# A change to a kernel

A Trainium2 kernel in raw Bass. Each change is traced through the code before it is run; then its result is given, and at the end why.

## The inputs

From the reference program:

~~~python
D_MODEL = 1024
BATCH = 1
SEQ = 256
DEPTH = 1
MEM_LEN = 256
ROPE_THETA = 500000.0
EPS = 1e-6
NEG = -1e30
Q_BLOCK = 128
N_BRANCH = 3
BRANCH_WIDTH = 512
A_HEADS = 8
A_HEAD_DIM = 64
A_ROT = A_HEAD_DIM // 4
IDX_HEADS = 8
IDX_DIM = 64
IDX_ROT = IDX_DIM // 4
TOPK_MAX = 256
B_HEADS = 8
B_NOPE = 64
B_ROPE = 32
B_VDIM = 64
B_QK = B_NOPE + B_ROPE
B_Q_RANK = 384
B_KV_RANK = 256
M_HEADS = 4
M_HEAD_DIM = 128
SPLITS = (
    A_HEADS * A_HEAD_DIM,
    A_HEADS * A_HEAD_DIM,
    A_HEADS * A_HEAD_DIM,
    IDX_HEADS * IDX_DIM,
    IDX_DIM,
    IDX_HEADS,
    BRANCH_WIDTH,
    B_Q_RANK,
    B_KV_RANK,
    B_ROPE,
    BRANCH_WIDTH,
    M_HEADS * M_HEAD_DIM,
    BRANCH_WIDTH,
    N_BRANCH * D_MODEL,
)
D_IN = (4 * A_HEADS * A_HEAD_DIM + IDX_DIM + IDX_HEADS + BRANCH_WIDTH
        + B_Q_RANK + B_KV_RANK + B_ROPE + BRANCH_WIDTH
        + M_HEADS * M_HEAD_DIM + BRANCH_WIDTH + N_BRANCH * D_MODEL)
CHUNK = 64
DA_HEADS = 4
DA_QK_DIM = D_MODEL // 16
def setup_inputs(seed=0):
    out = dict(first_inputs(seed))
    for name, value in second_inputs(seed + 1).items():
        if name != "x":
            out[name + "_2"] = value
    return out
def setup_inputs(seed=0):
    import zlib
    import numpy as np
    out = dict(_drawn_inputs(seed))
    spreads = {}
    factors = {'g_qn_a': 4.446,
     'g_kn_a': 7.616,
     'g_cq': 5.809,
     'g_ckv': 5.054,
     'g_qn_b': 5.232,
     'g_kn_b': 5.168,
     'g_mem': 8.0,
     'g_qn_m': 6.777,
     'g_kn_m': 7.871,
     'da_out_norm_2': 2.77,
     'norm_cross_2': 8.0,
     'norm_mem_2': 4.029,
     'cross_q_norm_2': 8.0,
     'cross_k_norm_2': 5.317,
     'b_group_2': 28.64,
     'b_expert_2': 29.377,
     'gla_out_norm_2': 4.15,
     'norm_ffn_2': 8.0}
    for name, (base, spread) in spreads.items():
        noise = np.random.default_rng([zlib.crc32(name.encode()), seed]).standard_normal(out[name].shape)
        drawn = base * np.exp(spread * noise) if base else spread * noise
        out[name] = __import__('jax').numpy.asarray(drawn.astype(out[name].dtype))
    for name, factor in factors.items():
        out[name] = (out[name] * factor).astype(out[name].dtype)
    return out
~~~

## The kernel

This version passes the check below. Parts that the changes do not touch are left out, as marked.

~~~python
import math
from contextlib import ExitStack
import numpy as np
import concourse.bass as bass
from concourse import mybir
F32 = mybir.dt.float32
I32 = mybir.dt.int32
BF16 = mybir.dt.bfloat16
U32 = mybir.dt.uint32
ALU = mybir.AluOpType
ACT = mybir.ActivationFunctionType
AX_X = mybir.AxisListType.X
P = 128
D = 1024
S = 256
TT = S // P
KD = D // P
EPS = 1e-6
NEG = -1e30
TAKEN = -3e38
# ... lines 21 to 23 left out
N_EXPERTS = 32
# ... lines 25 to 27 left out
GROUP = 4
CAP = 128 // GROUP
GROUPS = N_EXPERTS // GROUP
LAM_INIT = 0.8 - 0.6 * math.exp(0.0)
RSQRT_SEED = float(0x5F3759DF)
SLOT = KD * 512
RING = 4
# ... lines 35 to 41 stand in the diff
    with ctx:
        def sb(name, cols, dt=F32, parts=P):
            return ctx.enter_context(nc.sbuf_tensor(name, [parts, cols], dt))
        def sem(name):
            return ctx.enter_context(nc.semaphore(name))
# ... lines 47 to 49 left out
        ZT = BIG1[:, 0:3072]
        PT = BIG1[:, 3072:4096]
        X = BIG1[:, 4096:6144]
# ... lines 53 to 56 left out
        XT = BIG2[:, 3328:5376]
        R1 = sb("R1", TT * D)
        R2 = sb("R2", KD * S)
        R4 = sb("R4", 1536)
        R5 = sb("R5", 4096)
        SQE = sb("SQE", SLOT)
        ident = sb("ident", P)
# ... lines 64 to 74 stand in the diff
        GB = sb("GB", GB_N)
        pos_i = sb("pos_i", TT, I32)
        trig = PJ[:, 7936:8128]
        iota_i = trig[:, 0:64].bitcast(I32)
# ... lines 79 to 85 stand in the diff
        GR = EX[0:GC_N, 512:640]
        ROT = PT[:, 0:512]
# ... lines 88 to 90 left out
        RS = sb("RS", 32)
        SMALL = sb("SMALL", 80)
        FLAG = sb("FLAG", 1, I32)
        slots = [ring[:, i * SLOT:(i + 1) * SLOT] for i in range(RING)] + [PJ[:, 0:SLOT], PJ[:, SLOT:2 * SLOT]]
        def v2(t, n=D):
            return t[:, 0:TT * n].rearrange("p (t n) -> p t n", t=TT)
        def kt(ap, k):
            return ap.rearrange("p (k s) -> p k s", k=k)
        X3, R1v, R3v = v2(X), v2(R1), v2(R3)
        ZTv = v2(ZT)
        XT3, R2T = kt(XT[:, :], KD), kt(R2[:, :], KD)
# ... lines 102 to 109 left out
        KT4 = kt(R5[:, 2048:3072], 4)
        KIT = R5[:, 2048:2304]
# ... lines 112 to 118 stand in the diff
        KEN = PJ[:, 6656:7680].rearrange("p (c n d) -> p c n d", c=2, n=4)
        ATT = R5[:, 3072:4096].rearrange("p (t h q) -> p t h q", t=TT, h=4)
# ... lines 121 to 134 left out
        def rt(c, *dims):
            n = int(np.prod(dims))
            ap = RT[:, c:c + n]
# ... lines 138 to 149 stand in the diff
        M_pick, M_gpick = (R3[:, 768 + i * 256:1024 + i * 256].rearrange("p (t n) -> p t n", t=TT) for i in range(2))
        spare = [R5[:, :], SQE[:, :], BIG2[:, 1280:5376], BIG1[:, 2048:6144]]
        OUT = v2(R1)
        ACC = [ctx.enter_context(nc.psum_tensor(f"ACC{i}", [P, 1024], F32)) for i in range(2)]
        AUX = [ctx.enter_context(nc.psum_tensor(f"AUX{i}", [P, 512], F32)) for i in range(4)]
# ... lines 155 to 161 left out
        consts_ready = sem("consts_ready")
# ... lines 163 to 169 left out
        rows_squared = sem("rows_squared")
        mem_scaled = sem("mem_scaled")
        rows_normed = sem("rows_normed")
# ... lines 173 to 187 left out
        decay_a = sem("decay_a")
        decay_e = sem("decay_e")
# ... lines 190 to 204 stand in the diff
        moe_input = sem("moe_input")
        moe_gate = sem("moe_gate")
# ... lines 207 to 228 left out
        router_landed = sem("router_landed")
# ... lines 230 to 281 left out
        def slot_of(name):
            c = chunk_at[name]
            width = chunks[c][1]
            k = SLOT // width
            return slots[c % RING][:, 0:k * width].rearrange("p (k n) -> p k n", k=k)
        acc_no, aux_no, aux_uses, last_job = {}, {}, [0] * 4, {}
        def wait_full(eng, key):
            if key in acc_no:
                n = acc_no[key]
                eng.wait_ge(acc_full[n % 2], n // 2 + 1)
                return ACC[n % 2]
            b, n = aux_no[key]
            eng.wait_ge(aux_full[b], n + 1)
            return AUX[b]
        def wait_drained(eng, key):
            if key in acc_no:
                n = acc_no[key]
                eng.wait_ge(acc_free[n % 2], n // 2 + 1)
            else:
                b, n = aux_no[key]
                eng.wait_ge(aux_free[b], n + 1)
        def free_sem(key):
            return acc_free[acc_no[key] % 2] if key in acc_no else aux_free[aux_no[key][0]]
# ... lines 305 to 312 left out
        first_unit, n_units = {}, 0
# ... lines 314 to 322 left out
        jobs = {}
        for t in range(TT):
# ... lines 325 to 334 left out
            jobs["km", t] = [R1v[:, t, 128 * j:128 * j + 128] for j in range(4)]
            jobs["dq", t] = [DQ[:, t, 128 * j:128 * j + 128] for j in range(4)]
# ... lines 337 to 343 stand in the diff
        for t in range(TT):
            jobs["mix", t, 0] = [MIXA[:, t, 128 * j:128 * j + 128] for j in range(4)]
            jobs["mix", t, 1] = [MIXG[:, t, 128 * j:128 * j + 128] for j in range(4)]
# ... lines 347 to 358 stand in the diff
                  (GF[:, :], A["norm_ffn_2"][0].rearrange("(p k) -> p k", k=KD))]
# ... lines 360 to 368 left out
        def _(pe):
            def acc(key):
                n = len(acc_no)
                acc_no[key] = n
                if n >= 2:
                    pe.wait_ge(acc_free[n % 2], n // 2)
                return ACC[n % 2], acc_full[n % 2]
            def aux(b, key):
                n = aux_uses[b]
                aux_uses[b] += 1
                aux_no[key] = (b, n)
                if n:
                    pe.wait_ge(aux_free[b], n)
                return AUX[b], aux_full[b]
            def wait_chunk(name):
                c = chunk_at[name]
                pe.wait_ge(slot_landed[c % RING], landed_value[c])
            def project(name, lhs, k=KD, a=0, width=512, key=None, between=None):
                wait_chunk(name)
                bank, full = acc(key or name)
# ... lines 389 to 427 left out
            def turn(b, key):
                bank, full = aux(b, key)
                for j, src in enumerate(jobs[key]):
                    mm = nc.tensor.transpose(bank[0:src.shape[1], j * P:(j + 1) * P], src, ident[:, :])
                mm.then_inc(full, 1)
            def turn_rows(name, n, tiles=range(TT), spread=2):
                for t in tiles:
                    pe.wait_ge(rows_normed, 2 * n + t + 1)
                    for g in range(2):
                        turn(spread * t + g, (name, t, g))
            def wait_turned(name, tiles=range(TT)):
                for t in tiles:
                    for g in range(2):
                        wait_drained(pe, (name, t, g))
# ... lines 442 to 662 left out
            for t in range(TT):
                bank, full = aux(3, ("gla", t))
                for h in range(4):
# ... lines 666 to 668 left out
                    for c in range(2):
                        if 2 * t + c:
                            mm = nc.tensor.matmul(bank[64 * c:64 * c + 64, h * P:(h + 1) * P],
                                                  QLZ[:, h, t * P + 64 * c:t * P + 64 * c + 64],
                                                  ST[:, 2 * t + c - 1, h // 2, :], start=False, stop=(c == 1),
                                                  skip_group_check=True)
# ... lines 675 to 710 left out
            for t in range(TT):
                for g in range(2):
                    turn(2 * t + g, ("xk", t, g))
# ... lines 714 to 770 stand in the diff
                return stream[n % STREAM]
# ... lines 772 to 792 stand in the diff
                mm.then_inc(moe_turned, 1)
# ... lines 794 to 798 left out
                w = [kt(wait_weights(g, 2, e), 4) for e in range(GROUP)]
# ... lines 800 to 806 left out
                for h in range(2):
                    pe.wait_ge(moe_out[h], g + 1)
                    for t in range(TT):
                        nc.tensor.matmul(ACC[t][:, h * 512:(h + 1) * 512], M_place[:, t * P:(t + 1) * P],
                                         M_o[:, h * 512:(h + 1) * 512], start=False, stop=False, skip_group_check=True)
# ... lines 812 to 823 stand in the diff
                with pe.Fori(0, N_EXPERTS) as e:
                    for s in range(3):
                        pe.wait_ge(all_landed[s], e * 16 + 16)
                    for t in range(TT):
# ... lines 828 to 839 left out
                        for k in range(4):
                            for h in range(2):
                                mm = nc.tensor.matmul(ACC[t][:, h * 512:(h + 1) * 512], M_hidt[:, k, :],
                                                      all_down[:, k, h * 512:(h + 1) * 512], start=False, stop=False,
                                                      skip_group_check=True)
# ... lines 845 to 851 stand in the diff
        def _(sp):
            sp.dma_start(R1v, rows(A["mem"])).then_inc(mem_landed, 16)
            for dst, src in gains:
                sp.dma_start(dst, src).then_inc(gains_landed, 16)
            for c, (name, width, parts) in enumerate(chunks):
                if c >= RING:
                    wait_full(sp, last_job[chunks[c - RING][0]])
                for first, src in parts:
                    k, n = src.shape[1], src.shape[2]
                    dst = slot_of(name)[:, 0:k, first:first + n]
                    sp.dma_start(dst, src).then_inc(slot_landed[c % RING], 16)
                if c == 0:
                    sp.dma_start(X3, rows(A["x"])).then_inc(x_landed, 16)
                if c == RING - 1:
                    for dst, src in small:
                        sp.dma_start(dst, src, allow_slow_non_contiguous=dst.dtype == I32).then_inc(small_landed, 16)
                if name == "wout0":
                    wait_full(sp, ("merged", 1, 1))
                    wait_full(sp, ("merged", 1, 0))
# ... lines 871 to 878 stand in the diff
                        n = load_no(g, kind, e)
                        if n in (2, 3):
                            wait_full(sp, last_job[f"wcq{n - 2}"])
                        elif n == 4:
# ... lines 883 to 891 stand in the diff
                        sp.dma_start(stream[n % STREAM], w[g * GROUP + e].rearrange("(p k) n -> p (k n)", p=P)).then_inc(
                            moe_landed[n % STREAM], 16)
            sp.wait_ge(flag_ready, 1)
            fullest = sp.value_load(FLAG[0:1, 0:1])
            with sp.If(fullest > CAP):
                sp.wait_ge(moe_down, GROUPS)
                for w, dst, landed in ((WG, all_gates[0], 0), (WU, all_gates[1], 1), (WD, all_down, 2)):
                    sp.dma_start(dst, w[0].rearrange("(p k) n -> p k n", p=P)).then_inc(all_landed[landed], 16)
# ... lines 900 to 911 left out
        def _(pool):
            steps = [0]
            def link(ins):
                steps[0] += 1
                ins.then_inc(pool_steps, 1)
                pool.wait_ge(pool_steps, steps[0])
# ... lines 918 to 920 left out
            g.memset(past[:, :], 1.0)
# ... lines 922 to 928 stand in the diff
            g.tensor_copy(iota[:, :], iota_i[:, :])
            g.affine_select(out=ident[:, :], in_=ident[:, :], compare_op=ALU.not_equal, fill=1.0, base=0,
# ... lines 931 to 935 left out
            g.affine_select(out=future[:, :], in_=future[:, :], compare_op=ALU.is_gt, fill=0.0, base=0,
                            pattern=[[-1, P]], channel_multiplier=1)
# ... lines 938 to 946 stand in the diff
                tab = [trig[:, c + 16 * t:c + 16 * t + 16].rearrange("p (d s) -> p d s", s=step)[:, :, 0]
                       .unsqueeze(1).unsqueeze(1).broadcast_to([P, groups, 2, half]) for c in (160, 128)]
# ... lines 949 to 986 left out
            g.memset(causal[0:64, 192:256], NEG).then_inc(pads_cleared, 1)
# ... lines 988 to 991 left out
            pool.wait_ge(decay_e, 1)
# ... lines 993 to 998 stand in the diff
            steps = [0]
            def link(ins):
                steps[0] += 1
                ins.then_inc(act_steps, 1)
                act.wait_ge(act_steps, steps[0])
            def square_rows(n, src, junk, ready, tiles=range(TT)):
                for r in ready:
                    wait_drained(act, r) if r in acc_no else act.wait_ge(*r)
                for t in tiles:
                    last = a_.activation(junk[:, t, :], src[:, t, :], ACT.Square, scale=D ** -0.5,
                                         accum_out=SMALL[:, 64 + t:65 + t])
                last.then_inc(rows_squared, 1)
# ... lines 1011 to 1023 left out
            def drain_turned(key, dst, n, rows_=P):
                t = key[1]
                drain(key, [(dst[0:rows_, :, t * P:(t + 1) * P],
                             lambda b: b[0:rows_, 0:n * P].rearrange("p (k q) -> p k q", k=n))])
# ... lines 1028 to 1199 left out
            for t in range(TT):
# ... lines 1201 to 1205 left out
                if t:
                    for k in range(TT):
                        for h in range(2):
                            drain_turned(("xk", k, h), CK8[:, 4 * h:4 * h + 4, :], 4)
# ... lines 1210 to 1217 stand in the diff
                act.wait_ge(moe_gate, g + 1)
                a_.activation(M_gated, AUX[2][:, :], ACT.Tanh, scale=0.5).then_inc(moe_tanh, 1)
                act.wait_ge(moe_picks_turned, g + 1)
                a_.activation(M_place, AUX[3][:, 0:256], ACT.Copy).then_inc(moe_picks_t, 1)
                act.wait_ge(moe_down, g + 1)
                for h in range(2):
                    a_.activation(M_o[:, h * 512:(h + 1) * 512], AUX[2 + h][:, :], ACT.Copy).then_inc(moe_out[h], 1)
            act.wait_ge(flag_ready, 1)
            fullest = act.value_load(FLAG[0:1, 0:1])
            with act.If(fullest > CAP):
                with act.Fori(0, N_EXPERTS * TT) as u:
                    act.wait_ge(all_gate, u + 1)
                    a_.activation(M_gated, AUX[0][:, :], ACT.Tanh, scale=0.5).then_inc(all_tanh, 1)
            act.wait_ge(y_done, 1)
            a_.activation(OUT[:, 1, :], ACC[1][:, :], ACT.Copy).then_inc(out_ready2, 1)
        @block.vector
        def _(dve):
            v = nc.vector
            steps = [0]
            def link(ins):
# ... lines 1238 to 1244 stand in the diff
                seed = v.tensor_scalar(y.bitcast(I32), NWI[:, 0:n], -1.0, RSQRT_SEED, ALU.mult, ALU.add)
                if n > 1:
                    link(seed)
                if n == 1:
                    link(v.tensor_scalar(a, x, -0.5, None, ALU.mult))
                for k in range(3):
                    if n == 1:
                        link(v.scalar_tensor_tensor(out=b, in0=y, scalar=y, in1=a, op0=ALU.mult, op1=ALU.mult))
# ... lines 1253 to 1260 stand in the diff
                for t in range(TT):
                    v.tensor_scalar(dst[:, t, :], src[:, t, :], RS[:, t:t + 1], None, ALU.mult).then_inc(rows_normed, 1)
            def norm_tile(t, src, dst, squared):
                dve.wait_ge(rows_squared, squared)
                rsqrt(1, SMALL[:, 64 + t:65 + t])
                v.tensor_scalar(dst[:, t, :], src[:, t, :], RS[:, 0:1], None, ALU.mult).then_inc(rows_normed, 1)
            def drain_rows(name, dst, gain, tiles=range(TT), table=GC):
                for t in tiles:
                    for h in range(2):
                        key = (name, t, h)
                        bank = wait_full(dve, key)
                        v.tensor_tensor(dst[:, 4 * h:4 * h + 4, t * P:(t + 1) * P],
                                        bank[:, :].rearrange("p (k q) -> p k q", k=4),
                                        table[:, gain + 4 * h:gain + 4 * h + 4].unsqueeze(2).broadcast_to([P, 4, P]),
                                        ALU.mult).then_inc(free_sem(key), 1)
# ... lines 1276 to 1293 left out
            def hv(ap, h):
                return ap.rearrange("p (h w) -> p h w", h=h)
# ... lines 1296 to 1309 left out
                ins.then_inc(free_sem(("S", u)), 1)
# ... lines 1311 to 1326 left out
                free = free_sem(("O", u))
# ... lines 1328 to 1582 left out
            def apply_cross(T, gain, drained=None):
                def go():
                    if drained:
                        wait_drained(dve, drained)
                    for h in range(T.shape[1] // 256):
                        head = T[:, 256 * h:256 * h + 256]
# ... lines 1589 to 1593 left out
            def add_tile(key, t):
                bank = wait_full(dve, (key, t))
                v.tensor_tensor(X3[:, t, :], bank[:, :], X3[:, t, :], ALU.add).then_inc(free_sem((key, t)), 1)
                wait_drained(dve, (key, t))
            for t in range(TT):
                add_tile("wo", t)
                norm_tile(t, X3, ZTv, 6 + t)
                drain_rows("x2", XT3, GC_CROSS, [t])
            for t in range(TT):
                for h in range(2):
# ... lines 1604 to 1677 stand in the diff
                picks(M_gpick, 0, g)
# ... lines 1679 to 1741 left out
~~~

## The check

Each version is built for the chip and then run in the instruction-level simulator with its race detector on. The run must end, and the outputs must be finite and agree with the reference within bounds. A version can fail by a data race, a semaphore race, a deadlock, NaN or inf, wrong values, a read of memory that it has not written, or a refusal by the build. The simulator fills memory that was never written with NaN and refuses most reads of bytes that still belong to an earlier tile.

## Change 1, to the kernel above

~~~diff
--- before.py
+++ after.py
@@ -35,7 +35,7 @@
 STREAM = 10
 IN_QA, IN_KI, IN_ZA, IN_CQ, IN_CKV, IN_ZB, IN_QM, IN_ZM, IN_GATES = 0, 2048, 2120, 2632, 3016, 3304, 3816, 4328, 4840
 PJ_QA, PJ_KA, PJ_VA, PJ_QI, PJ_KI, PJ_WI, PJ_CKV, PJ_KR, PJ_CQ, PJ_QM, PJ_W = 0, 512, 1024, 1536, 2048, 2112, 2120, 2376, 2408, 2792, 3304
-GC_NORM, GC_MEM, GC_MIX, GC_CROSS, GC_MEM2, GC_CQ, GC_CKV, GC_GATEB, GC_N = 0, 8, 16, 24, 32, 40, 43, 45, 47
+GC_NORM, GC_MEM, GC_MIX, GC_CROSS, GC_MEM2, GC_CQ, GC_CKV, GC_GATEB, GC_FFN, GC_N = 0, 8, 16, 24, 32, 40, 43, 45, 47, 55
 GB_A, GB_B, GB_M, GB_DA, GB_DAO, GB_GLAO, GB_X, GB_ROUTE, GB_LAM, GB_N = 0, 128, 320, 576, 704, 832, 960, 1472, 1508, 1764
 def two_block_layer(nc, A, out):
     ctx = ExitStack()
@@ -64,11 +64,11 @@
         causal = sb("causal", S)
         past = sb("past", P)
         future = sb("future", P)
-        before = sb("before", P)
+        before = sb("before", P, BF16)
+        ones_h = sb("ones_h", P, BF16)
+        zeros_h = sb("zeros_h", P, BF16)
         ones = sb("ones", P)
-        zeros = sb("zeros", P)
         iota = sb("iota", 64)
-        pref = sb("pref", 16)
         freq = sb("freq", 16)
         GC = sb("GC", GC_N)
         GF = sb("GF", KD)
@@ -79,7 +79,7 @@
         GW = PJ[0:16, 7680:7936]
         GRT = R4[0:16, 0:S]
         WR = R4[:, 0:KD * 36]
-        RT = R4[:, 512:1056]
+        RT = R4[:, 512:1184]
         SQ = SQE[:, 0:2048]
         SME = SQE[:, 2048:4096]
         SM, EX = SME[:, 0:1024], SME[:, 1024:2048]
@@ -112,7 +112,6 @@
         QBT, KBT = kt(R5[:, 0:2048], 8), kt(R5[:, 2048:4096], 8)
         QMT, KMT = kt(R5[:, 0:1024], 4), kt(R5[:, 1024:2048], 4)
         IX3, SEL3 = v2(IX, S), v2(SEL, S)
-        R_sel = RT[:, 0:64].rearrange("p (t n) -> p t n", t=TT)
         DQ, DK, DV, GV, GG = (PJ[:, i * 1024:(i + 1) * 1024].rearrange("p (t n) -> p t n", t=TT) for i in range(5))
         KNZ, KPZ, QLZ = (kt(ZT[:, i * 1024:(i + 1) * 1024], 4) for i in range(3))
         QP, QN, KE = (kt(PJ[:, 5120 + i * 512:5632 + i * 512], 2) for i in range(3))
@@ -138,12 +137,14 @@
             if len(dims) == 2:
                 return ap.rearrange("p (t n) -> p t n", t=dims[0])
             return ap.rearrange("p (t g j) -> p t g j", t=dims[0], g=dims[1]) if len(dims) == 3 else ap
-        R_log, R_m, R_m1, R_m2 = rt(64, TT, 36), rt(136, TT), rt(138, TT), rt(140, TT)
-        R_w4, R_gs, R_w8, R_el = rt(144, TT, 4), rt(152, TT, 4), rt(160, TT, 8), rt(176, TT, 8)
-        R_s1, R_s2, R_big = rt(192, TT, 8), rt(208, TT, 8), rt(224, TT, 4, 8)
-        R_dif, R_dif4, R_dif2 = RT[:, 288:298], rt(288, TT, 4), rt(296, TT)
-        R_exp, R_exp4, R_exp2 = RT[:, 300:310], rt(300, TT, 4), rt(308, TT)
-        R_gate, R_rank, R_over = rt(320, TT, 34), rt(400, TT, 34), rt(480, TT, 32)
+        R_log, R_left, R_open = rt(0, TT, 40), rt(80, TT, 8), rt(96, TT, 4)
+        R_top, R_first, R_two = rt(104, TT, 8), rt(120, TT, 8), rt(136, TT, 8)
+        R_le, R_rest, R_rank = rt(152, TT, 32), rt(216, TT, 32), rt(280, TT, 32)
+        R_dif, R_exp = rt(344, TT, 37), rt(418, TT, 37)
+        R_den, R_full = rt(492, TT), rt(494, 1)
+        R_gate, R_over = rt(496, TT, 32), rt(560, TT, 32)
+        SELH = rt(624, TT, 16).bitcast(BF16)
+        R_rs = SMALL[:, 76:78]
         M_xt = kt(R1[:, 0:1024], KD)
         M_o, M_gated, M_hid = R2[:, 0:1024], R2[:, 1024:1536], R2[:, 1536:2048]
         M_hidt, M_place = kt(R3[:, 0:512], 4), R3[:, 512:768]
@@ -190,15 +191,19 @@
         gla_products = sem("gla_products")
         gla_padded = sem("gla_padded")
         mix_ready = sem("mix_ready")
-        route_work = sem("route_work")
+        router_scaled = sem("router_scaled")
         route_exp = sem("route_exp")
+        rows_out = sem("rows_out")
+        x3_squared = sem("x3_squared")
+        x3_scale = sem("x3_scale")
+        rows_scaled = sem("rows_scaled")
+        x3_summed = sem("x3_summed")
         route_ready = sem("route_ready")
-        rank_ready = sem("rank_ready")
         flag_ready = sem("flag_ready")
         dve_steps = sem("dve_steps")
         act_steps = sem("act_steps")
         pool_steps = sem("pool_steps")
-        x_in_sum = sem("x_in_sum")
+        x3_done = sem("x3_done")
         moe_landed = [sem(f"moe_landed{i}") for i in range(STREAM)]
         moe_picks = sem("moe_picks")
         moe_gathered = sem("moe_gathered")
@@ -337,7 +342,7 @@
             jobs["dk", t] = [DK[:, t, 128 * j:128 * j + 128] for j in range(4)]
             for g in range(2):
                 for name, view in (("mem", R1v), ("x0", ZTv), ("merged", R1v), ("mem2", R3v), ("x1", ZTv),
-                                   ("x2", ZTv), ("x3", ZTv), ("xq", v2(R2)), ("xk", R1v)):
+                                   ("x2", ZTv), ("x3", X3), ("all", ZTv), ("xq", v2(R2)), ("xk", R1v)):
                     jobs[name, t, g] = [view[:, t, 512 * g + 128 * j:512 * g + 128 * j + 128] for j in range(4)]
         MIXA = R4[:, 0:1024].rearrange("p (t n) -> p t n", t=TT)
         MIXG = GG
@@ -347,12 +352,12 @@
         gains = [(GR[r:r + n, :], A[name][0].rearrange("(k p) -> k p", p=P)) for name, r, n in (
             ("g_norm", GC_NORM, 8), ("g_mem", GC_MEM, 8), ("norm_mix_2", GC_MIX, 8), ("norm_cross_2", GC_CROSS, 8),
             ("norm_mem_2", GC_MEM2, 8), ("g_cq", GC_CQ, 3), ("g_ckv", GC_CKV, 2),
-            ("gla_gate_b_2", GC_GATEB, 2))]
+            ("gla_gate_b_2", GC_GATEB, 2), ("norm_ffn_2", GC_FFN, 8))]
         small = [(GB[:, c:c + n], A[name][0:1, :].broadcast_to([P, n])) for name, c, n in (
             ("g_qn_a", GB_A, 64), ("g_kn_a", GB_A + 64, 64), ("g_qn_b", GB_B, 96), ("g_kn_b", GB_B + 96, 96),
             ("g_qn_m", GB_M, 128), ("g_kn_m", GB_M + 128, 128), ("da_q_norm_2", GB_DA, 64), ("da_k_norm_2", GB_DA + 64, 64),
             ("da_out_norm_2", GB_DAO, 128), ("gla_out_norm_2", GB_GLAO, 128), ("cross_q_norm_2", GB_X, 256),
-            ("cross_k_norm_2", GB_X + 256, 256), ("b_group_2", GB_ROUTE, 4), ("b_expert_2", GB_ROUTE + 4, 32),
+            ("cross_k_norm_2", GB_X + 256, 256), ("b_expert_2", GB_ROUTE, 32), ("b_group_2", GB_ROUTE + 32, 4),
             ("lambda_q1_2", GB_LAM, 64), ("lambda_k1_2", GB_LAM + 64, 64), ("lambda_q2_2", GB_LAM + 128, 64),
             ("lambda_k2_2", GB_LAM + 192, 64))]
         small += [(pos_i[:, :], A["positions"][0].rearrange("(t p) -> p t", p=P)), (GW[:, :], A["gla_gate_w_2"][0]),
@@ -714,57 +719,90 @@
             turn_queries(1)
             wait_turned("xq")
             wait_turned("xk")
-            attend("C", 0, 4)
-            for t in range(TT):
-                bank, full = acc(("wco", t))
-                for head in range(4):
-                    if t == 0:
-                        if head < 3:
-                            attend("C", 4 + head, 5 + head)
-                        wait_drained(pe, ("O", first_unit["C"] + head))
-                    elif head == 2:
-                        turn_rows("x3", 4, [0])
-                    for h in range(2):
-                        wait_chunk(f"wco{h}")
-                        for i in (2 * head, 2 * head + 1):
-                            mm = nc.tensor.matmul(bank[:, h * 512:(h + 1) * 512], XT3[:, i, t * P:(t + 1) * P],
-                                                  slot_of(f"wco{h}")[:, i, :], start=(i == 0), stop=(i == KD - 1),
-                                                  skip_group_check=True)
+            def start_sum(t):
+                for h in range(2):
+                    wait_drained(pe, ("wcq", t, h))
+                for h in range(2):
+                    nc.tensor.matmul(ACC[t][:, h * 512:(h + 1) * 512], ident[:, :], X3[:, t, h * 512:(h + 1) * 512],
+                                     start=True, stop=False, skip_group_check=True)
+            WR3 = WR[:, :].rearrange("p (k n) -> p k n", k=KD)
+            def add_wco(t, h, ks):
+                wait_chunk(f"wco{h}")
+                for i in ks:
+                    mm = nc.tensor.matmul(ACC[t][:, h * 512:(h + 1) * 512], XT3[:, i, t * P:(t + 1) * P],
+                                          slot_of(f"wco{h}")[:, i, :], start=False, stop=False, skip_group_check=True)
+                return mm
+            def turn_x3(b, t, h):
+                pe.wait_ge(rows_out, 2 * t + h + 1)
+                turn(b, ("x3", t, h))
+            def score_experts(t):
+                bank, full = aux(3, ("router", t))
+                for i in range(KD):
+                    if i % 4 == 0:
+                        wait_drained(pe, ("x3", t, i // 4))
+                    mm = nc.tensor.matmul(bank[:, 0:36], R2T[:, i, t * P:(t + 1) * P], WR3[:, i, :],
+                                          start=(i == 0), stop=(i == KD - 1))
                 mm.then_inc(full, 1)
-            for h in range(2):
-                last_job[f"wco{h}"] = ("wco", 1)
-            pe.wait_ge(router_landed, 32)
-            bank, full = aux(2, "router")
-            WR3 = WR[:, :].rearrange("p (k n) -> p k n", k=KD)
-            def start_sum(t):
-                wait_drained(pe, ("wco", t))
-                for h in range(2):
-                    mm = nc.tensor.matmul(ACC[t][:, h * 512:(h + 1) * 512], ident[:, :], X3[:, t, h * 512:(h + 1) * 512],
-                                          start=True, stop=False, skip_group_check=True)
-                return mm
-            for t in range(TT):
+            def count_before(t):
+                pe.wait_ge(route_ready, t + 1)
+                bank, full = aux(3, ("ranks", t))
+                mm = nc.tensor.matmul(bank[:, 0:32], before[:, :], SELH[:, t, :], start=True, stop=(t == 0))
                 if t:
-                    start_sum(0)
-                    turn_rows("x3", 4, [1], spread=0)
-                wait_turned("x3", [t])
-                for i in range(KD):
-                    mm = nc.tensor.matmul(bank[:, 36 * t:36 * t + 36], XT3[:, i, t * P:(t + 1) * P], WR3[:, i, :],
-                                          start=(i == 0), stop=(i == KD - 1))
-            mm.then_inc(full, 1)
-            start_sum(1).then_inc(x_in_sum, 1)
-            pe.wait_ge(route_ready, 1)
-            bank, full = aux(1, "ranks")
-            nc.tensor.matmul(bank[:, 0:32], before[:, :], R_sel[:, 0, :], start=True, stop=True)
-            nc.tensor.matmul(bank[:, 32:64], before[:, :], R_sel[:, 1, :], start=True, stop=False)
-            nc.tensor.matmul(bank[:, 32:64], ones[:, :], R_sel[:, 0, :], start=False, stop=True)
-            nc.tensor.matmul(bank[:, 64:96], ones[:, :], R_sel[:, 0, :], start=True, stop=False)
-            nc.tensor.matmul(bank[:, 64:96], ones[:, :], R_sel[:, 1, :], start=False, stop=True).then_inc(full, 1)
-            def gather():
+                    mm = nc.tensor.matmul(bank[:, 0:32], ones_h[:, :], SELH[:, 0, :], start=False, stop=True)
+                mm.then_inc(full, 1)
+            def clear_rows(h):
+                wait_drained(pe, ("x3", 0, h))
+                nc.tensor.matmul(AUX[h][:, :], zeros_h[:, :], ones_h[:, :].unsqueeze(1).broadcast_to([P, 4, P]),
+                                 start=True, stop=False, skip_group_check=True)
+            def gather(t):
+                for k in range(KD):
+                    mm = nc.tensor.matmul(AUX[k // 4][:, (k % 4) * P:(k % 4 + 1) * P], ZTv[:, t, k * P:(k + 1) * P],
+                                          M_pick[:, t, :], start=False, stop=(t == TT - 1), skip_group_check=True)
+                    if t and k % 4 == 3:
+                        mm.then_inc(moe_gathered, 1)
+            def gather_next(g):
                 for k in range(KD):
                     for t in range(TT):
                         mm = nc.tensor.matmul(AUX[k // 4][:, (k % 4) * P:(k % 4 + 1) * P], ZTv[:, t, k * P:(k + 1) * P],
                                               M_pick[:, t, :], start=(t == 0), stop=(t == TT - 1))
-                mm.then_inc(moe_gathered, 1)
+                    if k % 4 == 3:
+                        mm.then_inc(moe_gathered, 1)
+            start_sum(0)
+            attend("C", 0, 2)
+            start_sum(1)
+            attend("C", 2, 4)
+            for head in range(4):
+                if head < 3:
+                    attend("C", 4 + head, 5 + head)
+                wait_drained(pe, ("O", first_unit["C"] + head))
+                for h in range(2):
+                    mm = add_wco(0, h, (2 * head, 2 * head + 1))
+            mm.then_inc(x3_done, 1)
+            add_wco(1, 0, range(0, 4))
+            turn_x3(0, 0, 0)
+            turn_x3(1, 0, 1)
+            add_wco(1, 0, range(4, KD)).then_inc(x3_done, 1)
+            pe.wait_ge(router_scaled, 1)
+            score_experts(0)
+            clear_rows(0)
+            clear_rows(1)
+            add_wco(1, 1, range(0, 4))
+            turn_x3(2, 1, 0)
+            add_wco(1, 1, range(4, KD)).then_inc(x3_done, 1)
+            count_before(0)
+            turn_x3(2, 1, 1)
+            score_experts(1)
+            pe.wait_ge(moe_picks, 1)
+            pe.wait_ge(rows_scaled, 1)
+            gather(0)
+            count_before(1)
+            pe.wait_ge(rows_scaled, 2)
+            pe.wait_ge(moe_picks, 2)
+            gather(1)
+            wait_drained(pe, ("ranks", 1))
+            bank, full = aux(3, "totals")
+            nc.tensor.matmul(bank[:, 0:32], ones_h[:, :], SELH[:, 0, :], start=True, stop=False)
+            nc.tensor.matmul(bank[:, 0:32], ones_h[:, :], SELH[:, 1, :], start=False, stop=True).then_inc(full, 1)
             def wait_weights(g, kind, e):
                 n = load_no(g, kind, e)
                 pe.wait_ge(moe_landed[n % STREAM], 16 * (n // STREAM + 1))
@@ -772,21 +810,20 @@
             def expert_rows(bank, g, kind, done):
                 w = [kt(wait_weights(g, kind, e), KD) for e in range(GROUP)]
                 for k in range(KD):
+                    if k % 4 == 0:
+                        pe.wait_ge(moe_input, 2 * g + k // 4 + 1)
                     for e in range(GROUP):
                         r = slice(CAP * e, CAP * e + CAP)
                         mm = nc.tensor.matmul(bank[r, :], M_xt[:, k, r], w[e][:, k, :], start=(k == 0), stop=(k == KD - 1))
                 mm.then_inc(done, 1)
-            pe.wait_ge(moe_picks, 1)
-            wait_drained(pe, "router")
-            wait_drained(pe, "ranks")
-            gather()
             for g in range(GROUPS):
-                pe.wait_ge(moe_input, g + 1)
                 expert_rows(AUX[2], g, 0, moe_gate)
+                if g == 0:
+                    wait_drained(pe, "totals")
                 expert_rows(AUX[3], g, 1, moe_up)
                 if g + 1 < GROUPS:
-                    pe.wait_ge(moe_picks, g + 2)
-                    gather()
+                    pe.wait_ge(moe_picks, g + 3)
+                    gather_next(g + 1)
                 pe.wait_ge(moe_hidden, g + 1)
                 for j in range(4):
                     mm = nc.tensor.transpose(AUX[2][:, j * P:(j + 1) * P], M_hid[:, j * P:(j + 1) * P], ident[:, :])
@@ -812,12 +849,12 @@
             pe.wait_ge(flag_ready, 1)
             fullest = pe.value_load(FLAG[0:1, 0:1])
             with pe.If(fullest > CAP):
-                pe.wait_ge(moe_input, GROUPS)
+                pe.wait_ge(moe_input, 2 * GROUPS)
                 for h in range(2):
                     pe.wait_ge(moe_out[h], GROUPS)
                 for t in range(TT):
                     for g in range(2):
-                        for j, src in enumerate(jobs["x3", t, g]):
+                        for j, src in enumerate(jobs["all", t, g]):
                             mm = nc.tensor.transpose(AUX[2 * t + g][:, j * P:(j + 1) * P], src, ident[:, :])
                 mm.then_inc(all_rows_turned, 1)
                 pe.wait_ge(all_input, 1)
@@ -845,7 +882,7 @@
                         mm.then_inc(all_added, 1)
             for t in range(TT):
                 for h in range(2):
-                    mm = nc.tensor.matmul(ACC[t][:, h * 512:(h + 1) * 512], zeros[:, 0:64].bitcast(BF16),
+                    mm = nc.tensor.matmul(ACC[t][:, h * 512:(h + 1) * 512], zeros_h[:, :],
                                           causal[:, :].bitcast(BF16), start=False, stop=True, skip_group_check=True)
             mm.then_inc(y_done, 1)
         @block.sync
@@ -871,8 +908,8 @@
                     sp.dma_start(R1v, rows(A["mem_2"])).then_inc(mem2_landed, 16)
             wait_full(sp, ("mix", 1, 1))
             wait_full(sp, ("mix", 1, 0))
-            for name, a, b in (("w_group_2", 0, 4), ("w_expert_2", 4, 36)):
-                sp.dma_start(kt(WR, KD)[:, :, a:b], A[name][0].rearrange("(p k) n -> p k n", k=KD)).then_inc(router_landed, 16)
+            for name, a, b in (("w_group_2", 32, 36), ("w_expert_2", 0, 32)):
+                sp.dma_start(kt(WR, KD)[:, :, a:b], A[name][0].rearrange("(k p) n -> p k n", p=P)).then_inc(router_landed, 16)
             for g in range(GROUPS):
                 for kind, w in enumerate((WG, WU, WD)):
                     for e in range(GROUP):
@@ -883,9 +920,10 @@
                             wait_full(sp, ("S", first_unit["C"] + 3))
                             wait_full(sp, ("T", first_unit["C"] + 3))
                         elif n in (6, 7):
-                            wait_full(sp, last_job[f"wco{n - 6}"])
-                        elif n == 8:
-                            sp.wait_ge(x_in_sum, 1)
+                            sp.wait_ge(x3_done, n - 4)
+                        elif n == 9:
+                            wait_full(sp, ("x3", 1, 1))
+                            sp.wait_ge(rows_scaled, 2)
                         elif n >= STREAM:
                             before_g, before_kind = (n - STREAM) // GROUP // 3, (n - STREAM) // GROUP % 3
                             sp.wait_ge((moe_gate, moe_up, moe_down)[before_kind], before_g + 1)
@@ -922,7 +960,8 @@
             g.memset(future[:, :], 1.0)
             g.memset(before[:, :], 1.0)
             g.memset(ones[:, :], 1.0)
-            g.memset(zeros[:, :], 0.0)
+            g.memset(ones_h[:, :], 1.0)
+            g.memset(zeros_h[:, :], 0.0)
             for j in range(16):
                 g.memset(freq[:, j:j + 1], float(np.float32(THETA) ** np.float32(-j / 16)))
             link(g.iota(iota_i[:, :], pattern=[[1, 64]], base=0, channel_multiplier=0))
@@ -938,9 +977,8 @@
             link(g.affine_select(out=before[:, :], in_=before[:, :], compare_op=ALU.is_gt, fill=0.0, base=0,
                                  pattern=[[1, P]], channel_multiplier=-1))
             link(g.memset(past[0:64, 64:128], 0.0))
-            link(g.memset(future[64:128, 0:64], 0.0))
-            g.tensor_scalar(pref[:, 0:8], iota[:, 0:8], -1.0, 8.0, ALU.mult, ALU.add)
-            g.tensor_scalar(pref[:, 8:12], iota[:, 0:4], -1.0, 4.0, ALU.mult, ALU.add).then_inc(consts_ready, 1)
+            g.memset(future[64:128, 0:64], 0.0).then_inc(consts_ready, 1)
+            pool.wait_ge(consts_ready, 1)
             g.memset(QPAD, 0.0).then_inc(pads_cleared, 1)
             def rope(view, t, off, half, step, groups):
                 x = view[:, :, off:off + 2 * half].rearrange("p g (a d) -> p g a d", a=2)
@@ -993,6 +1031,14 @@
             g.tensor_tensor(QP, kt(GQ, 2), kt(EP, 2), ALU.mult)
             g.tensor_tensor(QN, kt(GQ, 2), kt(EN, 2), ALU.mult)
             g.tensor_tensor(KE, kt(GK, 2), kt(EE, 2), ALU.mult).then_inc(gla_products, 1)
+            for t in range(TT):
+                wait_full(pool, ("mix", t, 0))
+            g.memset(R_log[:, :, 36:40], NEG)
+            g.memset(R_first, -TAKEN)
+            g.memset(R_two, -TAKEN)
+            pool.wait_ge(router_landed, 32)
+            g.tensor_tensor(kt(WR, KD), kt(WR, KD), GC[:, GC_FFN:GC_FFN + KD].unsqueeze(2).broadcast_to([P, KD, 36]),
+                            ALU.mult).then_inc(router_scaled, 1)
         @block.scalar
         def _(act):
             a_ = nc.scalar
@@ -1210,8 +1256,24 @@
                 for h in range(2):
                     drain_turned(("xq", t, h), CQ8[:, 4 * h:4 * h + 4, :], 4)
             soften("C")
-            for t in range(TT):
-                square_rows(5, X3, ZTv, [("wco", t)], [t])
+            def square_x3(t, h):
+                act.wait_ge(rows_out, 2 * t + h + 1)
+                a_.activation(ZTv[:, t, h * 512:(h + 1) * 512], X3[:, t, h * 512:(h + 1) * 512], ACT.Square,
+                              scale=D ** -0.5, accum_out=SMALL[:, 64 + 2 * t + h:65 + 2 * t + h]).then_inc(x3_squared, 1)
+            def scale_rows(t):
+                act.wait_ge(x3_scale, t + 1)
+                a_.activation(ZTv[:, t, :].rearrange("q (k p) -> q k p", k=KD), X3[:, t, :].rearrange("q (p k) -> q k p", k=KD),
+                              ACT.Copy, scale=R_rs[:, t:t + 1]).then_inc(rows_scaled, 1)
+            square_x3(0, 0)
+            square_x3(0, 1)
+            for h in range(2):
+                drain_turned(("x3", 0, h), R2T[:, 4 * h:4 * h + 4, :], 4)
+            square_x3(1, 0)
+            scale_rows(0)
+            drain_turned(("x3", 1, 0), R2T[:, 0:4, :], 4)
+            square_x3(1, 1)
+            drain_turned(("x3", 1, 1), R2T[:, 4:8, :], 4)
+            scale_rows(1)
             act.wait_ge(route_exp, 1)
             a_.activation(R_exp, R_dif, ACT.Exp).then_inc(route_exp, 1)
             for g in range(GROUPS):
@@ -1238,7 +1300,7 @@
                 steps[0] += 1
                 ins.then_inc(dve_steps, 1)
                 dve.wait_ge(dve_steps, steps[0])
-            def rsqrt(n, src):
+            def rsqrt(n, src, out=None):
                 x, y, a, b = (NW[:, i * 32:i * 32 + n] for i in range(4))
                 link(v.tensor_scalar(x, src, EPS, None, ALU.add))
                 link(v.tensor_scalar(NWI[:, 0:n], x.bitcast(I32), 1, None, ALU.logical_shift_right))
@@ -1253,8 +1315,11 @@
                     else:
                         link(v.tensor_tensor(a, y, y, ALU.mult))
                         link(v.scalar_tensor_tensor(out=b, in0=a, scalar=-0.5, in1=x, op0=ALU.mult, op1=ALU.mult))
-                    dst = RS[:, 0:n] if k == 2 else y
-                    link(v.scalar_tensor_tensor(out=dst, in0=b, scalar=1.5, in1=y, op0=ALU.add, op1=ALU.mult))
+                    dst = y if k < 2 else RS[:, 0:n] if out is None else out
+                    ins = v.scalar_tensor_tensor(out=dst, in0=b, scalar=1.5, in1=y, op0=ALU.add, op1=ALU.mult)
+                    if k == 2 and out is not None:
+                        return ins
+                    link(ins)
             def norm_rows(n, src, dst, squared):
                 dve.wait_ge(rows_squared, squared)
                 rsqrt(2, SMALL[:, 64:66])
@@ -1604,74 +1669,80 @@
                     c = slice(t * D + h * 512, t * D + h * 512 + 512)
                     norm_heads(SQ[:, c], 2, 256, apply_cross(R2[:, c], GB_X, ("wcq", t, h)), 1)
             attention("C")
-            for t in range(TT):
-                add_tile("wco", t)
-                dve.wait_ge(rows_squared, 8 + t)
-                rsqrt(1, SMALL[:, 64 + t:65 + t])
-                v.tensor_scalar(ZTv[:, t, :].rearrange("q (k p) -> q k p", k=KD),
-                                X3[:, t, :].rearrange("q (p k) -> q k p", k=KD), RS[:, 0:1], None,
-                                ALU.mult).then_inc(rows_normed, 1)
-                drain_rows("x3", XT3, 0, [t], GF)
-            b4 = lambda ap, n: ap.unsqueeze(2).broadcast_to([P, TT, n])
-            bank = wait_full(dve, "router")
-            v.tensor_tensor(R_log, bank[:, 0:72].rearrange("p (t n) -> p t n", t=TT),
-                            GB[:, GB_ROUTE:GB_ROUTE + 36].unsqueeze(1).broadcast_to([P, TT, 36]),
-                            ALU.add).then_inc(free_sem("router"), 1)
-            wait_drained(dve, "router")
-            lg, le = R_log[:, :, 0:4], R_log[:, :, 4:36].rearrange("p t (g j) -> p t g j", g=4)
-            def first_best(x, n, m, w, one, pr):
-                link(v.tensor_reduce(m, x, AX_X, ALU.max))
-                link(v.tensor_tensor(w, x, b4(m, n), ALU.is_equal))
-                link(v.tensor_tensor(w, w, pr.unsqueeze(1).broadcast_to([P, TT, n]), ALU.mult))
-                link(v.tensor_reduce(R_m, w, AX_X, ALU.max))
-                link(v.tensor_tensor(one, w, b4(R_m, n), ALU.is_equal))
-            first_best(lg, 4, R_m1, R_w4, R_gs, pref[:, 8:12])
-            link(v.tensor_tensor(R_dif4, lg, b4(R_m1, 4), ALU.subtract))
-            link(v.tensor_tensor(R_big, le, R_gs.unsqueeze(3).broadcast_to([P, TT, 4, 8]), ALU.mult))
-            link(v.tensor_reduce(R_el, R_big.rearrange("p t g j -> p t j g"), AX_X, ALU.add))
-            first_best(R_el, 8, R_m1, R_w8, R_s1, pref[:, 0:8])
-            link(v.scalar_tensor_tensor(out=R_el, in0=R_s1, scalar=NEG, in1=R_el, op0=ALU.mult, op1=ALU.add))
-            first_best(R_el, 8, R_m2, R_w8, R_s2, pref[:, 0:8])
-            v.tensor_tensor(R_dif2, R_m2, R_m1, ALU.subtract).then_inc(route_exp, 1)
-            dve.wait_ge(route_exp, 2)
-            link(v.tensor_reduce(R_m1, R_exp4, AX_X, ALU.add))
-            link(v.scalar_tensor_tensor(out=R_m2, in0=R_exp2, scalar=1.0, in1=R_m1, op0=ALU.add, op1=ALU.mult))
-            link(v.reciprocal(R_m1, R_m2))
-            link(v.tensor_tensor(R_m2, R_m1, R_exp2, ALU.mult))
-            link(v.tensor_tensor(R_w8, R_s1, b4(R_m1, 8), ALU.mult))
-            link(v.tensor_tensor(R_el, R_s2, b4(R_m2, 8), ALU.mult))
-            link(v.tensor_tensor(R_w8, R_w8, R_el, ALU.add))
-            link(v.tensor_tensor(R_s1, R_s1, R_s2, ALU.add))
-            for t in range(TT):
-                for dst, src in ((R_gate[:, t, 0:32], R_w8), (R_sel[:, t, :], R_s1)):
-                    ins = v.tensor_tensor(hv(dst, 4), R_gs[:, t, :].unsqueeze(2).broadcast_to([P, 4, 8]),
-                                          src[:, t, :].unsqueeze(1).broadcast_to([P, 4, 8]), ALU.mult)
-            ins.then_inc(route_ready, 1)
-            bank = wait_full(dve, "ranks")
-            link(v.tensor_reduce(R_m[:, 0:1], bank[:, 64:96], AX_X, ALU.max))
-            v.tensor_copy(FLAG[:, :], R_m[:, 0:1]).then_inc(flag_ready, 1)
-            rk = R_rank[:, :, 0:32]
-            link(v.scalar_tensor_tensor(out=rk, in0=bank[:, 0:64].rearrange("p (t n) -> p t n", t=TT), scalar=1.0,
-                                        in1=R_sel, op0=ALU.add, op1=ALU.mult))
-            link(v.tensor_scalar(rk, rk, -1.0, None, ALU.add))
-            link(v.tensor_scalar(R_over, rk, CAP - 0.5, 0.5, ALU.is_gt, ALU.mult))
-            v.tensor_tensor(R_over, R_over, R_gate[:, :, 0:32], ALU.mult).then_inc(free_sem("ranks"), 1)
-            wait_drained(dve, "ranks")
-            pl = iota[:, 0:CAP].unsqueeze(1).broadcast_to([P, GROUP, CAP])
+            def take_x3(t, h):
+                dve.wait_ge(x3_done, 1 + t + (t and h))
+                v.tensor_copy(X3[:, t, h * 512:(h + 1) * 512], ACC[t][:, h * 512:(h + 1) * 512]).then_inc(rows_out, 1)
+            def scale_of(t):
+                dve.wait_ge(x3_squared, 2 * t + 2)
+                dve.wait_ge(rows_out, 2 * t + 2)
+                c = 64 + 2 * t
+                v.tensor_tensor(SMALL[:, c:c + 1], SMALL[:, c:c + 1], SMALL[:, c + 1:c + 2], ALU.add).then_inc(x3_summed, 1)
+                dve.wait_ge(x3_summed, t + 1)
+                rsqrt(1, SMALL[:, c:c + 1], R_rs[:, t:t + 1]).then_inc(x3_scale, 1)
+                dve.wait_ge(x3_scale, t + 1)
+            def route(t):
+                bank = wait_full(dve, ("router", t))
+                v.scalar_tensor_tensor(out=R_log[:, t, 0:36], in0=bank[:, 0:36], scalar=R_rs[:, t:t + 1],
+                                       in1=GB[:, GB_ROUTE:GB_ROUTE + 36], op0=ALU.mult,
+                                       op1=ALU.add).then_inc(free_sem(("router", t)), 1)
+                wait_drained(dve, ("router", t))
+                link(v.tensor_reduce(R_first[:, t, 0:1], R_log[:, t, 32:36], AX_X, ALU.max))
+                link(v.match_replace(R_left[:, t, :], R_first[:, t, :], R_log[:, t, 32:40], TAKEN))
+                link(v.tensor_scalar(R_open[:, t, :], R_left[:, t, 0:4], -2e38, NEG, ALU.is_gt, ALU.mult))
+                link(v.tensor_tensor(hv(R_le[:, t, :], 4), hv(R_log[:, t, 0:32], 4),
+                                     R_open[:, t, :].unsqueeze(2).broadcast_to([P, 4, 8]), ALU.add))
+                link(v.max(R_top[:, t, :], R_le[:, t, :]))
+                link(v.tensor_copy(R_two[:, t, 0:2], R_top[:, t, 0:2]))
+                link(v.match_replace(R_rest[:, t, :], R_two[:, t, :], R_le[:, t, :], TAKEN))
+                v.tensor_scalar(SELH[:, t, :], R_rest[:, t, :], -2e38, None, ALU.is_lt).then_inc(route_ready, 1)
+            def rank(t):
+                dve.wait_ge(route_ready, t + 1)
+                bank = wait_full(dve, ("ranks", t))
+                v.scalar_tensor_tensor(out=R_rank[:, t, :], in0=bank[:, 0:32], scalar=1.0, in1=SELH[:, t, :], op0=ALU.add,
+                                       op1=ALU.mult).then_inc(free_sem(("ranks", t)), 1)
+                wait_drained(dve, ("ranks", t))
+            pl = iota[:, 1:CAP + 1].unsqueeze(1).broadcast_to([P, GROUP, CAP])
             permuted = M_hid.rearrange("q (k p) -> q p k", k=4)
             def picks(dst, t, g):
                 return v.tensor_tensor(dst[:, t, :].rearrange("p (e c) -> p e c", e=GROUP), pl,
                                        R_rank[:, t, GROUP * g:GROUP * g + GROUP].unsqueeze(2).broadcast_to([P, GROUP, CAP]),
                                        ALU.is_equal)
             def take_input(g):
-                dve.wait_ge(moe_gathered, g + 1)
-                for h in range(2):
-                    ins = v.tensor_tensor(M_xt[:, 4 * h:4 * h + 4, :], AUX[h][:, :].rearrange("p (k c) -> p k c", k=4),
-                                          GF[:, 4 * h:4 * h + 4].unsqueeze(2).broadcast_to([P, 4, P]), ALU.mult)
-                ins.then_inc(moe_input, 1)
-            picks(M_pick, 0, 0)
+                for h in range(2):
+                    dve.wait_ge(moe_gathered, 2 * g + h + 1)
+                    v.tensor_tensor(M_xt[:, 4 * h:4 * h + 4, :], AUX[h][:, :].rearrange("p (k c) -> p k c", k=4),
+                                    GF[:, 4 * h:4 * h + 4].unsqueeze(2).broadcast_to([P, 4, P]),
+                                    ALU.mult).then_inc(moe_input, 1)
+            take_x3(0, 0)
+            take_x3(0, 1)
+            scale_of(0)
+            route(0)
+            take_x3(1, 0)
+            rank(0)
+            picks(M_pick, 0, 0).then_inc(moe_picks, 1)
+            take_x3(1, 1)
+            scale_of(1)
+            route(1)
+            rank(1)
             picks(M_pick, 1, 0).then_inc(moe_picks, 1)
+            v.tensor_tensor(R_dif[:, :, 0:32], R_le, R_top[:, :, 0:1].broadcast_to([P, TT, 32]), ALU.subtract)
+            v.tensor_tensor(R_dif[:, :, 32:36], R_log[:, :, 32:36], R_first[:, :, 0:1].broadcast_to([P, TT, 4]), ALU.subtract)
+            v.tensor_tensor(R_dif[:, :, 36:37], R_top[:, :, 1:2], R_top[:, :, 0:1], ALU.subtract).then_inc(route_exp, 1)
             take_input(0)
+            dve.wait_ge(route_exp, 2)
+            link(v.tensor_reduce(R_den, R_exp[:, :, 32:36], AX_X, ALU.add))
+            link(v.scalar_tensor_tensor(out=R_den, in0=R_exp[:, :, 36], scalar=1.0, in1=R_den, op0=ALU.add, op1=ALU.mult))
+            link(v.reciprocal(R_den, R_den))
+            for t in range(TT):
+                ins = v.scalar_tensor_tensor(out=R_gate[:, t, :], in0=R_exp[:, t, 0:32], scalar=R_den[:, t:t + 1],
+                                             in1=SELH[:, t, :], op0=ALU.mult, op1=ALU.mult)
+            link(ins)
+            bank = wait_full(dve, "totals")
+            link(v.tensor_reduce(R_full, bank[:, 0:32], AX_X, ALU.max))
+            v.tensor_copy(FLAG[:, :], R_full).then_inc(flag_ready, 1)
+            link(v.tensor_scalar(R_over, R_rank, CAP + 0.5, 0.5, ALU.is_gt, ALU.mult))
+            v.tensor_tensor(R_over, R_over, R_gate, ALU.mult).then_inc(free_sem("totals"), 1)
+            wait_drained(dve, "totals")
             for g in range(GROUPS):
                 if g:
                     dve.wait_ge(moe_picks_turned, g)
~~~

### Trace

1. The diff, in order.
- Constants: `GC_FFN` = 47, `GC_N` = 55. GC grows by 8 columns, GR by 8 rows.
- Tensors: `before` becomes BF16; `ones_h` and `zeros_h` are new; `zeros` and `pref` go. RT becomes `R4[:, 512:1184]`.
- The R_* views are relaid, SELH is a BF16 view, R_rs is `SMALL[:, 76:78]`.
- Semaphores: router_scaled, rows_out, x3_squared, x3_scale, rows_scaled, x3_summed, x3_done in; route_work, rank_ready, x_in_sum out.
- Jobs: "x3" reads X3, "all" reads ZTv. Gains and small: norm_ffn_2 added, router biases reordered.
- PE: sums start in ACC before cross attention; x3 turns, router, counts and gather are interleaved over AUX[0..3].
- SP: WR layout, waits for n = 6, 7, 9.
- Pool: consts_ready moves; RT memsets and WR scaling are added.
- ACT: half-row squares, scaling, drains into R2T. DVE: routing is rewritten per tile.

2. Space. Per partition, 512 + 512 + 64 bytes (`before`, `zeros`, `pref`) become 768 bytes in three BF16 tensors; GC adds 32. The total shrinks by 288.

3. RT layout. Ends: R_log 80, R_left 96, R_open 104, R_top 120, R_first 136, R_two 152, R_le 216, R_rest 280, R_rank 344, R_dif 418, R_exp 492, R_den 494, R_full 495, R_gate 496..560, R_over 624, SELH 624..656. None overlap and 656 < 672. Any other users of R4[1056:1184] and `SMALL[:, 76:78]` would be in lines left out.

4. Does Pool's early memset hit live MIXA? MIXA tile 1 is R4[512:1024]. Pool does `wait_full(pool, ("mix", t, 0))` for both t, and those jobs are exactly the MIXA transposes. The PE block is traced first, so the keys exist. WR sits at R4[0:288]; SP loads it after both mix tiles, and Pool scales after `router_landed` 32. GC was consumed by earlier DVE drains that PE waited for, so Pool's read is ordered.

5. Router layout. WR is now "(k p) n -> p k n", GC_FFN is gain[k*128+p], and the x3 job turns contiguous 128-column blocks of X3 into R2T block 4h+j. All three name feature k*128+p. The RMS scale is applied after the product by `scalar=R_rs[:, t:t + 1]`. Weights in columns 0..31 and groups in 32..35 match the bias order.

6. Does `start_sum(0)` overwrite a live ACC bank? It waits for ("wcq", 0, 0) and (0, 1), and tile 1 likewise. The order of the wcq banks and attend's banks are in left-out lines. The old code held an open `acc` across attend steps 4 to 6, so those steps could not keep cycling ACC; steps 0 to 3 are not shown. Nothing printed shows a conflict.

7. x3_done: value 1 after tile 0, 2 after ACC[1] half 0, 3 after half 1. `1 + t + (t and h)` gives 1, 1, 2, 3. Each half is its own 2 KiB bank, so DVE reads ACC[1] half 0 while PE writes half 1 without collision. X3 is overwritten only after start_sum's reads, which precede x3_done on PE; matmuls complete in program order. ACC is read mid-group; the Trainium skill's PSUM page allows a synchronised read of a partial sum, and later matmuls add with start=False.

8. Run the order for deadlock.
- DVE takes tile 0 (rows_out 2). ACT squares twice (x3_squared 2), DVE makes x3_scale 1.
- PE turns into AUX[0], AUX[1], raises x3_done 2, waits router_scaled. ACT drains, PE scores into AUX[3], DVE routes: route_ready 1.
- PE finishes half 1 of tile 1 except that `turn_x3(2, 1, 0)` needs rows_out 3, which DVE gives after route(0) on x3_done 2. ACT squares, scales tile 0, drains AUX[2].
- `count_before(0)` needs route_ready 1; rank(0) follows, picks gives moe_picks 1, then take_x3(1, 1) needs x3_done 3, already due. rows_out 4 releases the second AUX[2] turn.
- ACT reaches x3_squared 4 and drains; score_experts(1), route(1), count_before(1), rank(1), moe_picks 2. ACT gives rows_scaled 2. gather(1) closes moe_gathered 2. No cycle.

9. AUX hazards. `clear_rows(h)` waits for the x3 (0, h) drain and writes zeros over all 512 columns with start=True, so the bits are set and gather's start=False adds to zero. AUX[2] is free for expert_rows because score_experts(1) waited for x3 (1, 1). AUX[3]: router, ranks and totals each pass through `aux(3, ...)`; expert_rows on it follows `wait_drained(pe, "totals")`.

10. Loop counts. moe_gathered and moe_input are now two per group: take_input(0) waits 1, 2; group 7 waits 15, 16; the fallback waits `2 * GROUPS`. moe_picks is 2 at start, one more per later group if the left-out tail increments as before; group 1 waits 3, group 7 waits 9. expert_rows' waits for moe_input 2g+2 cover the AUX[0], AUX[1] overwrite by gather_next. M_pick is overwritten after take_input has seen both halves, as far as printed.

11. SP slots. n = 6 waits x3_done 2 (wco0 last read), n = 7 waits 3 (wco1). n = 8 has no wait of its own: is it X? The `spare` order gives BIG2 before BIG1, so 8 holds XT, last read by add_wco(1, 1), that is x3_done 3, already waited. n = 9 covers X: `wait_full(sp, ("x3", 1, 1))` and `rows_scaled` 2. The exact `stream` list is left out; this fits it. ZTv uses BIG1[0:2048], outside the slot.

12. Routing arithmetic. R_first holds the group maximum and seven 3e38 values that match nothing; match_replace marks the first maximum, R_open is 0 there and -1e30 elsewhere. R_log 36:40 and the pads come from Pool's memset; router_scaled on the later Pool instruction orders them through PE to DVE. `R_first`, `R_two` and `R_log[:, t, 32:40]` are 8 wide. Top two experts are replaced by TAKEN, SELH is 1 there. Gate = exp(le - m1) / (group sum * (1 + exp(m2 - m1))), as before. Rank is one-based, zero when unselected; `iota[:, 1:CAP + 1]` and `CAP + 0.5` agree with that.

13. Same-engine reads. take_x3 to the rsqrt chain waits rows_out and x3_summed; R_rs is waited by x3_scale; the unlinked final step of rsqrt is the one carrying that increment. SELH is waited by route_ready, R_rank by wait_drained, R_gate by link(ins) on the last of two; the DVE queue is FIFO and R_over reads it steps later. ZTv squares and then scaled rows on ACT are separated by x3_squared through DVE to x3_scale.

14. Legality. Pool touches SBUF only. PSUM sources on DVE are one per instruction. BF16 matmuls write fp32. The zero product has 512 columns, one bank. ACT Copy takes a [P, 1] scale, which the ACTIVATE form provides. The ZTv relayout puts feature p*8+k at column k*128+p, matching weights "(p k) n" and GF.

15. Weighing. No printed line yields a failure. The riskiest new access is the stream load over X at n = 9, closed by the x3 full wait and `sp.wait_ge(rows_scaled, 2)`; next is the early RT memset, closed by the mix waits. The residue lies in unseen R4, SMALL and attend lines. The forecast is a pass.

Verdict before the run: it passes the check (chance of passing: 75 in 100).

### Result

The version passed the check. It also gave the right result on a Trainium2 chip.

## Why change 1 passed

A near version failed with a data race:

~~~text
PsumBankConflict: PSUM bank conflict (core 0): Activation READ(ACC0) and the earlier DVE READ(ACC0) both use PSUM bank 0, partitions 0-31, and nothing orders them: the earlier instruction is DVE instruction #669 and engine Activation is only synchronized with DVE instructions through #668.
Prior Instruction I-5484 : DVE TensorCopy wait:S[x3_done]>=1 out=[dt.float32@BIG1_set+4096:[[6144, 128], [1, 512]]] in=[dt.float32@ACC0_set:[[1024, 128], [1, 512]]]  update:S[rows_out]++1
[cut]
~~~

From that version to this one (the hunks that bear on the fault; 5 others are left out):

~~~diff
--- before.py
+++ after.py
@@ -1252,6 +1258,6 @@
             soften("C")
             def square_x3(t, h):
-                act.wait_ge(x3_done, 1 + t + (t and h))
-                a_.activation(SQ[:, (2 * t + h) * 512:(2 * t + h + 1) * 512], ACC[t][:, h * 512:(h + 1) * 512], ACT.Square,
+                act.wait_ge(rows_out, 2 * t + h + 1)
+                a_.activation(ZTv[:, t, h * 512:(h + 1) * 512], X3[:, t, h * 512:(h + 1) * 512], ACT.Square,
                               scale=D ** -0.5, accum_out=SMALL[:, 64 + 2 * t + h:65 + 2 * t + h]).then_inc(x3_squared, 1)
             def scale_rows(t):
~~~

The easiest place to break is who reads the finished sums in ACC. `take_x3` on DVE waits for `x3_done` and copies each ACC half into X3. The square on ACT must run near the same moment.

In the near version `square_x3` waited for the same event, `act.wait_ge(x3_done, 1 + t + (t and h))`, and read `ACC[t]`. DVE and Activation could then read one bank together with nothing ordering them. The message shows this: Activation READ(ACC0) against DVE TensorCopy I-5484, which waits on `S[x3_done]>=1` and writes `BIG1_set+4096`, the start of X. The ACT partner is likely `square_x3(0, 0)`, since the message prints only the DVE instruction.

Here the line is `act.wait_ge(rows_out, 2 * t + h + 1)` and the source is `X3[:, t, h * 512:(h + 1) * 512]`. DVE is the only engine that takes these halves out of ACC, and ACT reads SBUF after that half's copy has completed. `rows_out` is raised by the copy itself.

The rule is stated by the message and by the Trainium skill's PSUM page: two engines may not access one bank and quadrant at once, two reads included.

The trace in hindsight. The forecast was right. Steps 7, 8 and 13 carry it: 7 and 8 run `x3_done` and `rows_out` (1, 2, 3, 4) with DVE copying out of ACC, and 13 orders the ACT reuse of ZTv. None asks whether ACT also reads ACC, so the real risk closed only by implication; step 15 ranked the X load at n = 9 instead.

Step 1 is false in "Sums start in ACC before cross attention": `start_sum(1)` stands after `attend("C", 0, 2)`.

Steps 3, 6, 10 and 11 rested on left-out lines (R4 and SMALL users, attend's banks, the `moe_picks` tail, the `stream` order). The pass settles these doubts for the simulator, and the chip run gave the right result.

To carry over. When a change lets two engines use a fresh PSUM result, check whether both wait for the same producer semaphore and read the same bank. Have one engine copy it out, and let the other read that SBUF copy after the copy's own increment.
